# A change to a kernel

A Trainium2 kernel in raw Bass. Each change is traced through the code before it is run; then its result is given, and at the end why.

## The inputs

From the reference program:

~~~python
D_MODEL = 2048
BATCH = 1
SEQ = 256
DEPTH = 1
HEAD_DIM = 128
N_HEADS = D_MODEL // HEAD_DIM
N_HEADS_SB = N_HEADS // 2
N_HEADS_DIL = N_HEADS - N_HEADS_SB
D_SB = N_HEADS_SB * HEAD_DIM
D_DIL = N_HEADS_DIL * HEAD_DIM
QKV_WIDTH = 3 * (D_SB + D_DIL)
DILATED_BRANCHES = ((128, 1), (512, 4), (2048, 16))
QUERY_BLOCK = 128
D_FF = 5504
CONV_WIDTH = 3
ROPE_THETA = 10000.0
RMS_EPS = 1e-6
MIX_WIDTH = D_MODEL
LRU_WIDTH = MIX_WIDTH // 2
GMLP_WIDTH = MIX_WIDTH - LRU_WIDTH
IN_WIDTH = 2 * LRU_WIDTH + 2 * GMLP_WIDTH
LRU_HEADS = 8
LRU_HEAD_DIM = LRU_WIDTH // LRU_HEADS
CONV_WIDTH_2 = 4
CONV_LEFT = 2
LRU_C = 8.0
GMLP_HEADS = 8
GMLP_HEAD_DIM = GMLP_WIDTH // GMLP_HEADS
CHUNK = 128
PEER_HEADS = 8
PEER_KEYS = 128
PEER_EXPERTS = PEER_KEYS * PEER_KEYS
PEER_TOPK = 16
PEER_QDIM = 256
PEER_HALF = PEER_QDIM // 2
PEER_BLOCK = 128
EPS = 1e-6
_drawn_inputs = setup_inputs
def setup_inputs(seed=0):
    out = dict(first_inputs(seed))
    for name, value in second_inputs(seed + 1).items():
        if name != "x":
            out[name + "_2"] = value
    return out
def setup_inputs(seed=0):
    import zlib
    import numpy as np
    out = dict(_drawn_inputs(seed))
    spreads = {}
    factors = {'mix_norm_g_2': 3.428,
     'lru_b_a_2': 32.302,
     'lru_b_x_2': 8.0,
     'gmlp_ln_g_2': 35.243,
     'gmlp_ln_b_2': 38.586,
     'ffn_norm_g_2': 30.168,
     'final_norm_g_2': 8.019,
     'conv_b_2': 2.908,
     'gmlp_b_s_2': 3.747}
    for name, (base, spread) in spreads.items():
        noise = np.random.default_rng([zlib.crc32(name.encode()), seed]).standard_normal(out[name].shape)
        drawn = base * np.exp(spread * noise) if base else spread * noise
        out[name] = __import__('jax').numpy.asarray(drawn.astype(out[name].dtype))
    for name, factor in factors.items():
        out[name] = (out[name] * factor).astype(out[name].dtype)
    return out
~~~

## The kernel

This version passes the check below. Parts that the changes do not touch are left out, as marked.

~~~python
import concourse.bass as bass
from concourse import mybir
import numpy as np
F32 = mybir.dt.float32
F32R = mybir.dt.float32r
U32 = mybir.dt.uint32
F16 = mybir.dt.float16
ALU = mybir.AluOpType
ACT = mybir.ActivationFunctionType
# ... lines 10 to 16 stand in the diff
NF = FF // 128
EPS = 1e-6
# ... lines 19 to 22 left out
NR, NQ, LA = 3, 8, 4
RANGES = [(0, 43), (43, 86), (86, 128)]
NI = 43
# ... lines 26 to 38 left out
P_U, P_VV = [], []
# ... lines 40 to 46 left out
def on_pool(u):
    g = 2 * u
    if P_IN <= g < P_WO2:
# ... lines 50 to 76 stand in the diff
        if name not in sems:
            sems[name] = nc.alloc_semaphore("s_" + name)
        return sems[name]
    def at(name, kb, shape, dt=F32):
        return nc.alloc_sbuf_tensor_at(name, shape, dt, offset=BASE + int(kb * KB))
    RA, RB, RC = 78, 110, 142
    x = at("x", 0, [128, 2, D])
    raw = [at(f"raw{i}", 16 + 8 * i, [128, 4, 512]) for i in range(NR)]
    hiR = at("hiR", 40, [128, NQ, 512], F32R)
    loR = at("loR", 56, [128, NQ, 512], F32R)
    ident = at("ident", 72, [128, 128])
# ... lines 88 to 90 left out
    lv = at("lv", 74.625, [128, 96])
    lz = at("lz", 75.125, [128, 96])
# ... lines 93 to 99 stand in the diff
    QK = at("QK", RC + 16, [128, 4, 2, T])
    am_sb = at("am_sb", RC + 24, [128, 384])
# ... lines 102 to 133 left out
    lT = [at(f"lT{i}", RC + 48.5 + 9 * i, [128, 2, T]) for i in range(2)]
    lQ = [at(f"lQ{i}", RC + 50.5 + 9 * i, [128, 2, T]) for i in range(2)]
# ... lines 136 to 159 stand in the diff
    skT = at("skT", o + 8, [128, 16, 128])
    sc = [at(f"sc{i}", o + 16 + i, [128, 2, 128]) for i in range(2)]
# ... lines 162 to 165 left out
    ixu = at("ixu", o + 23.25, [128, 2, 2, 8, 16], U32)
    pos = at("pos", o + 25.25, [128, 2, 8, 16], U32)
    io16 = at("io16", o + 26.25, [128, 16])
    eq = at("eq", o + 26.375, [128, 128, 16])
# ... lines 170 to 177 stand in the diff
        tiles += [A[name][i] for i in range(n)]
    for a, b in RANGES:
        tiles += [A["u"][i] for i in range(a, b)] + [A["v"][i] for i in range(a, b)]
# ... lines 181 to 190 left out
    def split_hi(e, g):
# ... lines 192 to 196 left out
        if g >= NQ:
            e.wait_ge(S("piece"), g - NQ + 2)
        e.copy(hiR[:, r:r + 2, :], raw[n % NR][:, q:q + 2, :]).then_inc(S("hi"), 1)
    def split_lo(e, g, pool=False):
        if g >= NP or g % 2 or on_pool(g // 2) != pool:
            return
        n, r, q = g // 4, g % NQ, g % 4
        e.wait_ge(S("hi"), g // 2 + 1)
        e.tensor_tensor(loR[:, r:r + 2, :], raw[n % NR][:, q:q + 2, :], hiR[:, r:r + 2, :].bitcast(F32),
                        ALU.subtract).then_inc(S("lo_pool" if pool else "lo_dve"), 1)
    def wait_piece(e, g):
        if on_pool(g // 2):
# ... lines 209 to 223 stand in the diff
        hi, lo = hiR[:, g % NQ, :], loR[:, g % NQ, :]
        for tb in range(2):
# ... lines 226 to 229 left out
        m.then_inc(S("piece"), 1)
# ... lines 231 to 237 left out
    def dve_norm_scale(e, i, q):
        if q == 0:
            e.wait_ge(S(norm_load[i][0]), norm_load[i][1])
        for tb in range(2):
            e.scalar_tensor_tensor(norm_tmp[i][:, tb, quarter(q)], x[:, tb, quarter(q)], norm_rs[i][:, tb:tb + 1],
                                   norm_gain[i][:, quarter(q)], ALU.mult, ALU.mult).then_inc(S("ntmp"), 1)
    def pe_norm_turn(e, i, q):
        for tb in range(2):
# ... lines 246 to 254 left out
        for tb in range(2):
# ... lines 256 to 259 left out
        for tb in range(2):
# ... lines 261 to 271 left out
    def act_root(e, n, ss):
        e.activation(ss[:, 2:4], ss[:, 0:2], ACT.Sqrt, bias=eps, scale=1.0 / D).then_inc(S("sqrt"), 1)
# ... lines 274 to 277 left out
    def dve_sum_parts(e, n, col):
        e.reduce_sum(st[:, col + 8:col + 10], st[:, col:col + 8].rearrange("p (a b) -> p a b", a=2),
                     AX.X).then_inc(S("part"), 1)
# ... lines 281 to 286 left out
    def dve_out_evac(e, i, fb, end):
        cs = quarter(fb)
        if fb == 0:
            e.wait_ge(S(out_load[i][0]), out_load[i][1])
        e.wait_ge(S("piece"), end)
# ... lines 292 to 296 left out
    def act_out_square(e, i, fb, end):
        for tb in (1, 0):
# ... lines 299 to 303 left out
            e.activation(out_junk[i][:, tb, :], bank[out_banks[i][fb][tb]][:, :], ACT.Square,
                         accum_out=st[:, c:c + 1]).then_inc(S("fsq"), 1)
    def dve_branch(e, i):
# ... lines 307 to 311 left out
        for tb in range(2):
            for fb in range(4):
                cs = quarter(fb)
                e.scalar_tensor_tensor(x[:, tb, cs], out_fo[i][:, tb, cs], st[:, col + 12 + tb:col + 13 + tb],
                                       x[:, tb, cs], ALU.mult, ALU.add).then_inc(S("xb"), 1)
# ... lines 317 to 319 left out
    def act_branch(e, i):
        col = out_col[i]
        e.wait_ge(S("part"), 1 + 2 * i)
        act_root(e, 1 + 2 * i, st[:, col + 8:col + 14])
        for tb in range(2):
            for fb in range(4):
                e.wait_ge(S("xb"), 8 * i + 4 * tb + fb + 1)
                c = col + 16 + 4 * tb + fb
                e.activation(out_fo[i][:, tb, quarter(fb)], x[:, tb, quarter(fb)], ACT.Square,
                             accum_out=st[:, c:c + 1]).then_inc(S("xsq"), 1)
        e.wait_ge(S("part"), 2 + 2 * i)
# ... lines 331 to 402 left out
    def act_attention(e, s):
        j, left = divmod(s - 4, 4)
# ... lines 405 to 785 left out
        for tb in range(2):
# ... lines 787 to 807 left out
    def act_layer_norm(e, s):
        for tb in range(2):
            d = s - 2 * tb
            if d == 3:
                e.wait_ge(S("ln_c"), tb + 1)
                for i in range(2):
                    jk = (lR if i == 0 else lI)[tb][:, :, :].rearrange("p a t -> p (a t)")
                    e.activation(jk, gv[:, tb, quarter(i)], ACT.Square, accum_out=ln(tb, 4 + i)).then_inc(S("ln_sq"), 1)
# ... lines 816 to 818 left out
    def pool_layer_norm(e, s):
        for tb in range(2):
            if s - 2 * tb == 9:
# ... lines 822 to 824 left out
                e.tensor_tensor(gv[:, tb, :], gv[:, tb, :], lnb[:, :], ALU.add).then_inc(S("ln_out"), 1)
# ... lines 826 to 828 left out
    def pe_choice(e, s):
# ... lines 830 to 842 left out
        for n in range(2):
            if s - (DEC0 + DECP * n) == 13:
# ... lines 845 to 847 left out
                else:
                    e.wait_ge(S("sel"), 1)
# ... lines 850 to 852 left out
    def act_choice(e, s):
        c, d = divmod(s - 4, 4)
        if d == 0 and 0 <= c < 16:
            e.wait_ge(S("piece"), P_Q + 4 * c + 4)
            e.copy(qT[c][:, :], bank[c % 4][:, 0:T]).then_inc(S("qT"), 1)
        h, d = divmod(s - TK0, TKP)
        if d == 1 and 0 <= h < 8:
            for tb in range(2):
# ... lines 861 to 863 left out
                e.copy(sc[tb][:, :, :].rearrange("p a b -> p (a b)"), bank[4 + tb][:, 0:T]).then_inc(S("tk_cp"), 1)
        for n, tb in enumerate((1, 0)):
# ... lines 866 to 869 left out
            elif d == 14:
                e.wait_ge(S("d_tr"), n + 1)
                for i in range(2):
                    e.copy(selb[:, i, half(tb)], bank[4][:, i * 128:(i + 1) * 128]).then_inc(S("sel_ij"), 1)
                e.mul(selb[:, 2, half(tb)], bank[4][:, 256:384], 4096.0).then_inc(S("sel_g"), 1)
    def dve_choice(e, s):
        lo8, hi8 = slice(0, 8), slice(8, 16)
        chains = [(0, 0), (0, 1), (1, 0), (1, 1)]
        for h in range(8):
# ... lines 879 to 898 left out
            elif d == 7:
                for tb in range(2):
                    e.tensor_tensor(cand[tb][:, :, :], v16[tb][:, 0, :].unsqueeze(2).to_broadcast([128, 16, 16]),
                                    v16[tb][:, 1:2, :].to_broadcast([128, 16, 16]), ALU.add).then_inc(S("tk"), 1)
# ... lines 903 to 922 left out
        for n, tb in enumerate((1, 0)):
            d = s - (DEC0 + DECP * n)
            pa, pb, xi, xj, I_, J_, e1, g_ = fl
# ... lines 926 to 930 left out
            if d == 0:
# ... lines 932 to 938 stand in the diff
                e.wait_ge(S("dec"), 16 * n + 2)
                e.tensor_copy(pa[:, :], pu).then_inc(S("dec"), 1)
                e.wait_ge(S("dec"), 16 * n + 3)
                e.scalar_tensor_tensor(pb[:, :], pa[:, :], -16.0, pb[:, :], ALU.mult, ALU.add).then_inc(S("dec"), 1)
# ... lines 943 to 955 left out
            elif d in (3, 6):
                e.wait_ge(S("dec"), 16 * n + (7 if d == 3 else 11))
                e.reduce_sum((I_ if d == 3 else J_)[:, :], eq[:, :, :], AX.X).then_inc(S("dec"), 1)
            elif d == 7:
                e.tensor_tensor(v2(e1), bv, bv[:, :, 0:1].to_broadcast([128, 8, 16]), ALU.subtract).then_inc(S("dec"), 1)
            elif d == 9:
                e.wait_ge(S("d_exp"), n + 1)
                e.reduce_sum(sm, v2(e1), AX.X).then_inc(S("dec"), 1)
                e.wait_ge(S("dec"), 16 * n + 14)
                e.reciprocal(rc, sm).then_inc(S("dec"), 1)
# ... lines 966 to 986 stand in the diff
    def dve_gates(e, r, s):
        i0, i1 = RANGES[r]
        ni = i1 - i0
        for n in gate_at(r, s):
            k, v = NG * r + n, n % 2
            ts = slice(4 * n, 4 * n + 4)
            if k == 0:
                e.wait_ge(S("sel"), 2)
# ... lines 995 to 999 left out
            e.tensor_tensor(OI[v][:, :, 0:ni], selb[:, 0, ts].unsqueeze(2).to_broadcast([128, 4, ni]),
                            ioh[:, None, i0:i1].to_broadcast([128, 4, ni]), ALU.is_equal).then_inc(S("g_oi"), 1)
# ... lines 1002 to 1005 left out
    def pe_gates(e, r, s):
        ni = RANGES[r][1] - RANGES[r][0]
        for n in gate_at(r, s - 2):
            k, v, b = NG * r + n, n % 2, u_bank(r) + 2 + n % 2
            e.wait_ge(S("g_og"), k + 1)
            if n >= 2:
                e.wait_ge(S("g_ev"), k - 1)
# ... lines 1013 to 1017 left out
    def act_gates(e, r, s):
        ni = RANGES[r][1] - RANGES[r][0]
        for n in gate_at(r, s - 3):
            k, b = NG * r + n, u_bank(r) + 2 + n % 2
# ... lines 1022 to 1164 stand in the diff
            pe_norm_turn(e, 0, q)
        for fb in range(4):
# ... lines 1167 to 1181 left out
        for n, (fb, k) in enumerate(WO_ORDER):
# ... lines 1183 to 1207 left out
        for fb in range(4):
# ... lines 1209 to 1217 left out
        for fb in range(2):
# ... lines 1219 to 1234 left out
        for fb in range(4):
# ... lines 1236 to 1250 left out
        for c in range(16):
# ... lines 1252 to 1255 left out
            for q in range(4):
                if c == 0:
                    e.wait_ge(S("nlo"), 24 + 2 * q + 2)
                stationary(e, P_Q + 4 * c + q, q, XA, bank[c % 4][:, 0:T])
                pe_choice(e, 4 * c + q)
        for r, (i0, i1) in enumerate(RANGES):
# ... lines 1262 to 1290 stand in the diff
        e.activation(tmp0[:, 0, :], x[:, 0, :], ACT.Square, accum_out=ss[:, 0:1]).then_inc(S("x0sq"), 1)
        split_hi(e, 0)
# ... lines 1293 to 1312 left out
        for n in range(64):
            split_hi(e, P_WO + n + LA)
            act_attention(e, 128 + n)
            for fb, end in ((0, 30), (1, 31), (2, 47)):
                if n == end + 1:
# ... lines 1318 to 1320 left out
                    e.wait_ge(S("piece"), P_WO + end + 1)
                    act_out_square(e, 0, fb, P_WO + end + 1)
        e.wait_ge(S("piece"), P_UP)
# ... lines 1324 to 1331 left out
        for n in range(4 * NF):
            split_hi(e, P_DN + n + LA)
            act_ffn(e, 8 * NF + n)
            if n % NF == 0 and n:
                e.wait_ge(S("piece"), P_DN + n)
                act_out_square(e, 1, n // NF - 1, P_DN + n)
        e.wait_ge(S("piece"), P_GV)
# ... lines 1339 to 1358 left out
        e.wait_ge(S("part"), 5)
# ... lines 1360 to 1365 left out
        for r, (i0, i1) in enumerate(RANGES):
            n = 4 * (i1 - i0)
            for s in range(n):
# ... lines 1369 to 1392 stand in the diff
        pair = (2 * (fb % 2), 2 * (fb % 2) + 1)
        e.wait_ge(S("piece"), P_V + 16 * fb + 16)
        for tb in range(2):
            e.copy(vt[:, tb, quarter(fb)], bank[pair[tb]][:, :]).then_inc(S("vt"), 1)
    def act_gv(e, fb):
        e.wait_ge(S("piece"), P_GV + 16 * fb + 16)
        for tb in range(2):
            e.activation(gv[:, tb, quarter(fb)], bank[2 * fb + tb][:, :], ACT.Gelu_apprx_tanh).then_inc(S("gv"), 1)
    def act_x2_square(e, fb):
        for tb in range(2):
            e.wait_ge(S("x2"), 2 * fb + tb + 1)
            if fb:
# ... lines 1405 to 1418 stand in the diff
        e.memset(cst[:, 1:2], 1.0).then_inc(S("cst"), 1)
        e.wait_ge(S("x1"), 16)
        e.scalar_tensor_tensor(tmp0[:, 1, :], x[:, 1, :], 1.0, x[:, 1, :], ALU.mult, ALU.mult,
                               accum_out=ss[:, 1:2]).then_inc(S("x1sq"), 1)
# ... lines 1423 to 1483 left out
        for r, (i0, i1) in enumerate(RANGES):
            n = 4 * (i1 - i0)
            for s in range(n):
# ... lines 1487 to 1518 stand in the diff
        for tb in range(2):
            e.tensor_tensor(x[:, tb, quarter(fb)], x[:, tb, quarter(fb)], bank[2 * (fb % 2) + tb][:, :],
                            ALU.add).then_inc(S("x2"), 1)
    def dve_lambda(e, i):
# ... lines 1523 to 1529 left out
        if n == 0:
            e.tensor_scalar(z2, e_, 2.0, None, ALU.add).then_inc(S("lam"), 1)
# ... lines 1532 to 1537 left out
        elif n == 4:
            e.tensor_scalar(pl, z2, 1.0 / 17, 1.0 / 15, ALU.mult, ALU.add).then_inc(S("lam"), 1)
        elif 5 <= n < 19:
            if n % 2:
                e.tensor_tensor(pl, pl, z2, ALU.mult).then_inc(S("lam"), 1)
            else:
                e.tensor_scalar(pl, pl, 1.0 / (13 - (n - 6)), None, ALU.add).then_inc(S("lam"), 1)
# ... lines 1545 to 1548 left out
        elif n == 21:
            e.scalar_tensor_tensor(sp_, pl, 2.0, sp_, ALU.mult, ALU.add).then_inc(S("lam"), 1)
# ... lines 1551 to 1554 left out
    def pool_program(e):
# ... lines 1556 to 1566 left out
        for n in range(64):
            split_lo(e, P_WO2 + n + LA, True)
# ... lines 1569 to 1584 stand in the diff
        load(e, "x0", x[:, 0, :], A["x"][0])
        load(e, "x1", x[:, 1, :], A["x"][1])
        load(e, "gp", gp[:, :], A["g_pre_mix"].partition_broadcast(128))
# ... lines 1588 to 1593 left out
        for n in range(NR, NT):
# ... lines 1595 to 1604 left out
            elif n == P_DN // 4 + 4:
                e.wait_ge(S("piece"), P_DN)
                load(e, "ffn_const", g3[:, :], A["g_post_ffn"].partition_broadcast(128))
                load(e, "ffn_const", g4[:, :], A["g_mix2"].partition_broadcast(128))
            elif n == P_GV // 4 + 4:
                e.wait_ge(S("piece"), P_GV)
# ... lines 1611 to 1617 left out
            elif n == P_WO2 // 4 + 7:
                e.wait_ge(S("gm_lo"), 8)
                load(e, "peer_const", g5[:, :], A["g_ffn2"].partition_broadcast(128))
                load(e, "peer_const", skT[:, :, :], A["skT"])
                load(e, "peer_const", io16[:, :], A["iota"][0:16].partition_broadcast(128))
                load(e, "peer_const", ioh[:, :], A["iota_h"].partition_broadcast(128))
# ... lines 1624 to 1637 stand in the diff
                        e.wait_ge(S("gates"), 2 * p + i + 1)
                        load(e, f"lw{i}", lw[i][:, :, :], A["lw"][2 * p + 2 + i])
# ... lines 1640 to 1646 stand in the diff
    act_program(nc.scalar)
    dve_program(nc.vector)
    pool_program(nc.gpsimd)
def _constants():
# ... lines 1651 to 1659 left out
    for window, dil in ((128, 1), (512, 4), (2048, 16)):
        same = (qq - kk) % dil == 0
        dist = (qq - kk) // dil
# ... lines 1663 to 1668 stand in the diff
    cos, sin = np.cos(ang).T, np.sin(ang).T
    c["cosT"] = np.concatenate([cos, cos], 0)
    c["sinT"] = np.concatenate([-sin, sin], 0)
# ... lines 1672 to 1685 left out
def kernel(**inputs):
    import concourse.bacc as _bacc
    from concourse.bass_utils import run_bass_kernel_spmd as _run
    I = {n: np.asarray(a) for n, a in inputs.items()}
# ... lines 1690 to 1717 left out
    a["w_in2"] = _stat(np.concatenate(blocks, 1))
    a["w_out2"] = _mov(I["w_out_2"][0], [(fb, k) for fb in range(4) for k in WO2_ORDER])
    a["w_q"] = _stat(I["peer_w_q_2"][0])
# ... lines 1721 to 1729 stand in the diff
                       0).transpose(1, 2, 0, 3)
    c8 = lambda v: v.reshape(-1, 8, 128).transpose(2, 0, 1).reshape(128, -1)
    a["lv"] = np.concatenate([c8(I["conv_w_2"][0]), c8(I["conv_b_2"][0]), c8(I["lru_b_a_2"][0]),
# ... lines 1733 to 1744 left out
~~~

## The check

Each version is built for the chip and then run in the instruction-level simulator with its race detector on. The run must end, and the outputs must be finite and agree with the reference within bounds. A version can fail by a data race, a semaphore race, a deadlock, NaN or inf, wrong values, a read of memory that it has not written, or a refusal by the build. The simulator fills memory that was never written with NaN and refuses most reads of bytes that still belong to an earlier tile.

## Change 1, to the kernel above

~~~diff
--- before.py
+++ after.py
@@ -10,7 +10,7 @@
 AX = mybir.AxisListType
 D = 2048
 T = 256
-TS = 64
+TS = 32
 TD = T - TS
 KC = D // 128
 FF = 5504
@@ -50,27 +50,25 @@
         return u % 6 == 0
     if P_Q <= g < P_U[0]:
         return u % 3 == 0
-    for r, (a, b) in enumerate(RANGES):
-        if P_U[r] <= g < P_VV[r]:
-            return u % 2 == 0
-        if P_VV[r] <= g < P_VV[r] + 4 * (b - a):
-            return u % 3 == 0
     return False
 LO_COUNT, _n = [], {True: 0, False: 0}
 for _u in range(NP // 2):
     _n[on_pool(_u)] += 1
     LO_COUNT.append((_n[False], _n[True]))
-ROWS = TS
-SLOT = {90 + int(6.9 * k): k for k in range(2 * ROWS + 1)}
-LAST_SLOT = max(SLOT)
+ROWS = 128 * TS // 128
+NROW = 2 * ROWS
+PLACES = [P_U[r] + 4 + 10 * k for r in (1, 2) for k in range((16, 15)[r - 1])]
+PLACES += [P_VV[r] + NI + 3 + int(3.5 * k) for r in range(3) for k in range((36, 36, 26)[r])]
+SLOT = {p - P_U[0]: k for k, p in enumerate(sorted(PLACES))}
+assert len(SLOT) == 2 * NROW + 1
 def half(tb):
     return slice(tb * 128, (tb + 1) * 128)
 def quarter(fb):
     return slice(fb * 512, (fb + 1) * 512)
 class Mat:
     def __init__(self, at, name, kb, n=KC):
-        self.h = at(name + "h", kb, [128, n, T], F32R)
-        self.l = at(name + "l", kb + n, [128, n, T], F32R)
+        self.hl = at(name, kb, [128, 2, n, T], F32R)
+        self.h, self.l = self.hl[:, 0, :, :], self.hl[:, 1, :, :]
 def build(nc, A, out):
     sems = {}
     def S(name):
@@ -93,7 +91,8 @@
     st = at("st", 75.5, [128, 256])
     eps, one = cst[:, 0:1], cst[:, 1:2]
     XA, XB = Mat(at, "XA", RA), Mat(at, "XB", RB)
-    bank = [nc.alloc_psum_tensor(f"ps{i}", [128, 512], F32) for i in range(8)]
+    ps = nc.alloc_psum_tensor("ps", [128, 8, 512], F32)
+    bank = [ps[:, i, :] for i in range(8)]
     gp = at("gp", RC, [128, D])
     tmp0 = at("tmpx", RB, [128, 2, D])
     vt = at("vt", RC, [128, 2, D])
@@ -136,24 +135,25 @@
     lX = [at(f"lX{i}", RC + 52.5 + 9 * i, [128, T]) for i in range(2)]
     gm = [at(f"gm{i}", RC + 62.5 + i, [128, T]) for i in range(2)]
     junk3 = at("junk3", RB + 28, [128, 2, 512])
-    ring = [at(f"ring{i}", 8 * i, [128, D]) for i in range(2)]
+    ring = [at(f"ring{i}", 4 * i, [128, 1024]) for i in range(2)]
     SG = NI * TD / 256
-    S_, ah = at("S_", RB, [128, NI, TD]), at("ah", RB, [128, NI, TD], F32R)
-    G_, al = at("G_", RB + SG, [128, NI, TD]), at("al", RB + SG, [128, NI, TD], F32R)
+    S_, G_ = at("S_", RB, [128, NI, TD]), at("G_", RB + SG, [128, NI, TD])
+    hl = at("hl", RB, [128, 2, NI, TD], F32R)
+    ah, al = hl[:, 0, :, :], hl[:, 1, :, :]
     tmp3 = at("tmp4", RB, [128, 2, D])
     o = RB + 2 * SG
     OJ = [at(f"OJ{i}", o + i, [128, 4, 128], F16) for i in range(2)]
     OI = [at(f"OI{i}", o + 2 + 0.375 * i, [128, 4, NI], F16) for i in range(2)]
     OG = [at(f"OG{i}", o + 2.75 + 0.6875 * i, [128, 2, 4, NI], F16) for i in range(2)]
-    o = RB + 2 * SG + 6.25
+    o = RB + 2 * SG + 4.125
     selb = at("selb", o, [128, 4, T], F16)
     ioh = at("ioh", o + 2, [128, 128], F16)
     hrep, vsum = at("hrep", o + 2.25, [128, D]), at("vsum", o + 2.25, [128, D])
-    yT = at("yT", o + 10.25, [128, KC, TD])
-    idx = at("idx", o + 22.25, [128, ROWS], U32)
-    gs = at("gs", o + 22.5, [128, ROWS])
-    dots = at("dots", o + 22.75, [128, ROWS])
-    gated = at("gated", o + 23, [128, ROWS])
+    yT = [at("yT0", 8, [128, 8, TD]), at("yT1", o + 10.25, [128, 8, TD])]
+    idx = at("idx", 15, [128, ROWS, 2], U32)
+    gs = at("gs", 15.25, [128, ROWS])
+    dots = at("dots", 15.375, [128, ROWS, 2])
+    gated = at("gated", 15.625, [128, ROWS])
     o = RB + SG
     qT = [at(f"qT{i}", o - 16 + i, [128, T]) for i in range(16)]
     g5 = at("g5", o, [128, D])
@@ -170,8 +170,10 @@
     fl = [at(f"fl{i}", o + 34.375 + i / 2, [128, 128]) for i in range(8)]
     S_BUSY = int((SG - 16) * 256 / TD)
     xd = nc.dram_tensor("x_mid", [2, 128, D], F32)
+    xr = at("xr", RA, [128, 2, D])
     gf = at("gf", RA + 16, [128, D])
-    ot = at("ot", RA, [128, 2, D])
+    junk4 = at("junk4", RA + 24, [128, 3, 512])
+    sel4 = at("sel4", RA + 30, [128, 128])
     tiles = []
     for name, n in (("w_in_v", 16), ("w_in_qk", 32), ("w_out", 16), ("w_up", 86), ("w_down", 43), ("w_gv", 8),
                     ("w_in2", 24), ("w_out2", 16), ("w_q", 16)):
@@ -209,15 +211,25 @@
             e.wait_ge(S("lo_pool"), LO_COUNT[g // 2][1])
         else:
             e.wait_ge(S("lo_dve"), LO_COUNT[g // 2][0])
-    def stationary(e, g, q, X, dst, nt=T):
+    def experts_in(e, g, q, dst):
+        wait_piece(e, g)
+        hi, lo = hiR[:, g % NQ, :], loR[:, g % NQ, :]
+        both = dst[:, 0:2 * TD].rearrange("p (a t) -> p a t", a=2)
+        for j in range(4):
+            k = 4 * q + j
+            wh, wl = hi[:, j * 128:(j + 1) * 128], lo[:, j * 128:(j + 1) * 128]
+            e.matmul(both, wh, XA.hl[:, :, k, 0:TD], start=(k == 0), stop=False, skip_group_check=True)
+            m = e.matmul(dst[:, 0:TD], wl, XA.h[:, k, 0:TD], start=False, stop=(k == KC - 1), skip_group_check=True)
+        m.then_inc(S("piece"), 1)
+    def stationary(e, g, q, X, dst):
         wait_piece(e, g)
         hi, lo = hiR[:, g % NQ, :], loR[:, g % NQ, :]
         for j in range(4):
             k = 4 * q + j
             wh, wl = hi[:, j * 128:(j + 1) * 128], lo[:, j * 128:(j + 1) * 128]
-            e.matmul(dst, wh, X.h[:, k, 0:nt], start=(k == 0), stop=False)
-            e.matmul(dst, wh, X.l[:, k, 0:nt], start=False, stop=False)
-            m = e.matmul(dst, wl, X.h[:, k, 0:nt], start=False, stop=(k == KC - 1))
+            e.matmul(dst, wh, X.h[:, k, :], start=(k == 0), stop=False)
+            e.matmul(dst, wh, X.l[:, k, :], start=False, stop=False)
+            m = e.matmul(dst, wl, X.h[:, k, :], start=False, stop=(k == KC - 1))
         m.then_inc(S("piece"), 1)
     def moving(e, g, xh, xl, dsts, first, last):
         wait_piece(e, g)
@@ -932,7 +944,7 @@
                 e.wait_ge(S("tk"), 32 * 8)
                 if n:
                     e.wait_ge(S("sel"), 1)
-                    e.wait_ge(S("sp_ix"), 5)
+                    e.wait_ge(S("sp_ix"), 2 + 3 * (128 // TS))
                 e.tensor_copy(pb[:, :], pu).then_inc(S("dec"), 1)
                 e.wait_ge(S("dec"), 16 * n + 1)
                 e.tensor_scalar(pu, pu, 4, None, ALU.logical_shift_right).then_inc(S("dec"), 1)
@@ -966,21 +978,24 @@
                 e.wait_ge(S("dec"), 16 * n + 15)
                 e.tensor_tensor(v2(g_), v2(e1), rc.unsqueeze(2).to_broadcast([128, 8, 16]), ALU.mult).then_inc(S("dec"), 1)
             elif d == 10 and n == 0:
-                hi_, ids = slice(TD - 128, 128), xi
+                own, ids = slice(TD - 128, 128), xi
                 e.wait_ge(S("dec"), 16)
-                e.scalar_tensor_tensor(ids[hi_, :], I_[hi_, :], 128.0, J_[hi_, :], ALU.mult, ALU.add).then_inc(
+                e.scalar_tensor_tensor(ids[own, :], I_[own, :], 128.0, J_[own, :], ALU.mult, ALU.add).then_inc(
                     S("sp_ix"), 1)
                 e.wait_ge(S("sp_ix"), 1)
-                for j in range(2):
-                    ps, cs = slice(TS * j, TS * j + TS), slice(ROWS * j, ROWS * j + ROWS)
-                    e.tensor_copy(idx[ps, :], ids[hi_, cs]).then_inc(S("sp_ix"), 1)
-                    e.tensor_copy(gs[ps, :], g_[hi_, cs]).then_inc(S("sp_ix"), 1)
+                e.tensor_scalar(ids[own, :], ids[own, :], 2.0, None, ALU.mult).then_inc(S("sp_ix"), 1)
+                e.wait_ge(S("sp_ix"), 2)
+                for j in range(128 // TS):
+                    part, cs = slice(TS * j, TS * j + TS), slice(ROWS * j, ROWS * j + ROWS)
+                    e.tensor_copy(idx[part, :, 0], ids[own, cs]).then_inc(S("sp_ix"), 1)
+                    e.tensor_scalar(idx[part, :, 1], ids[own, cs], 1.0, None, ALU.add).then_inc(S("sp_ix"), 1)
+                    e.tensor_copy(gs[part, :], g_[own, cs]).then_inc(S("sp_ix"), 1)
             elif d == 14:
                 e.wait_ge(S("sel_g"), n + 1)
                 e.scalar_tensor_tensor(selb[:, 3, half(tb)], bank[4][:, 256:384], 4096.0, selb[:, 2, half(tb)],
                                        ALU.mult, ALU.subtract).then_inc(S("sel"), 1)
     GATE0 = [DEC0 + 2 * DECP + 2 - 4 * 16, 1, 1]
-    GATE_STEP = [2.3, 3.3, 3.2]
+    GATE_STEP = [2.0, 2.8, 2.7]
     NG = TD // 4
     def gate_at(r, s):
         return [n for n in range(NG) if GATE0[r] + int(GATE_STEP[r] * n) == s]
@@ -1022,143 +1037,181 @@
             e.wait_ge(S("g_mm"), k + 1)
             e.mul(G_[:, 0:ni, 4 * n:4 * n + 4], bank[b][:, 0:4 * ni].rearrange("p (t i) -> p i t", t=4),
                   1.0 / 4096).then_inc(S("g_ev"), 1)
-    def pool_act(e, r, p):
-        i, odd = divmod(p + 8, 2)
+    def act_u_part(e, r, s):
+        i, left = divmod(s - 5, 4)
         i0, i1 = RANGES[r]
-        if odd or not 0 <= i < i1 - i0:
+        if left or not 0 <= i < i1 - i0:
             return
-        e.wait_ge(S("s_gelu"), i0 + i + 1)
-        if i == 0:
-            e.wait_ge(S("g_ev"), NG * (r + 1))
-        e.tensor_tensor(G_[:, i, :], S_[:, i, :], G_[:, i, :], ALU.mult).then_inc(S("gated_s"), 1)
+        e.wait_ge(S("piece"), P_U[r] + 4 * i + 4)
+        if r == 0 and i == 0:
+            e.wait_ge(S("hrep"), 16 * (128 // TS))
+        elif r == 0 and i == S_BUSY:
+            e.wait_ge(S("sel"), 2)
+        e.copy(S_[:, i, :], bank[u_bank(r) + i % 2][:, TD:2 * TD]).then_inc(S("u_part"), 1)
+    def dve_u_sum(e, r, s):
+        i, left = divmod(s - 6, 4)
+        i0, i1 = RANGES[r]
+        if left or not 0 <= i < i1 - i0:
+            return
+        e.wait_ge(S("u_part"), i0 + i + 1)
+        e.tensor_tensor(S_[:, i, :], S_[:, i, :], bank[u_bank(r) + i % 2][:, 0:TD], ALU.add).then_inc(S("u_sum"), 1)
+    def act_gelu(e, r, s):
+        i, left = divmod(s - 8, 4)
+        i0, i1 = RANGES[r]
+        if left or not 0 <= i < i1 - i0:
+            return
+        e.wait_ge(S("u_sum"), i0 + i + 1)
+        e.activation(S_[:, i, :], S_[:, i, :], ACT.Gelu_apprx_tanh).then_inc(S("s_gelu"), 1)
+    def dve_gated(e, r, p):
+        i0, i1 = RANGES[r]
+        i = p + 12
+        if 0 <= i < i1 - i0 - 1:
+            todo = [i]
+        elif i == i1 - i0 + 1:
+            todo = [i1 - i0 - 1]
+        else:
+            return
+        for i in todo:
+            e.wait_ge(S("s_gelu"), i0 + i + 1)
+            if i == 0:
+                e.wait_ge(S("g_ev"), NG * (r + 1))
+            e.tensor_tensor(G_[:, i, :], S_[:, i, :], G_[:, i, :], ALU.mult).then_inc(S("gated_s"), 1)
     def act_act(e, r, p):
-        i, odd = divmod(p + 6, 2)
+        i = p + 9
         i0, i1 = RANGES[r]
-        if odd or not 0 <= i < i1 - i0:
+        if not 0 <= i < i1 - i0:
             return
         e.wait_ge(S("gated_s"), i0 + i + 1)
         e.copy(ah[:, i, :], G_[:, i, :]).then_inc(S("a_hi"), 1)
     def dve_act(e, r, p):
-        i, odd = divmod(p + 5, 2)
+        i = p + 7
         i0, i1 = RANGES[r]
-        if odd or not 0 <= i < i1 - i0:
+        if not 0 <= i < i1 - i0:
             return
         e.wait_ge(S("a_hi"), i0 + i + 1)
         e.tensor_tensor(al[:, i, :], G_[:, i, :], ah[:, i, :].bitcast(F32), ALU.subtract).then_inc(S("a_lo"), 1)
     def u_bank(r):
         return 4 * (r % 2)
-    def v_bank(r, h, b):
-        return (u_bank(r) + 4 * (1 - h)) % 8 + b
-    def experts_out(e, r, h, i, w):
+    def v_bank(r, f):
+        return (u_bank(r) + 4 * (1 - f % 2)) % 8
+    def experts_out(e, r, f, i):
         i0, i1 = RANGES[r]
-        g = P_VV[r] + 2 * (i1 - i0) * h + 2 * i + w
+        g = P_VV[r] + (i1 - i0) * f + i
         wait_piece(e, g)
         hi, lo = hiR[:, g % NQ, :], loR[:, g % NQ, :]
         for j in range(4):
-            c = 4 * w + j
             wh, wl = hi[:, j * 128:(j + 1) * 128], lo[:, j * 128:(j + 1) * 128]
-            dst = bank[v_bank(r, h, c // 2)][:, TD * (c % 2):TD * (c % 2) + TD]
-            e.matmul(dst, wh, ah[:, i, :], start=(i == 0 and c % 2 == 0), stop=False, skip_group_check=True)
-            e.matmul(dst, wh, al[:, i, :], start=False, stop=False, skip_group_check=True)
-            m = e.matmul(dst, wl, ah[:, i, :], start=False, stop=(i == i1 - i0 - 1), skip_group_check=True)
+            b = bank[v_bank(r, f) + j]
+            e.matmul(b[:, 0:2 * TD].rearrange("p (a t) -> p a t", a=2), wh, hl[:, :, i, :], start=(i == 0), stop=False,
+                     skip_group_check=True)
+            m = e.matmul(b[:, 0:TD], wl, hl[:, 0, i, :], start=False, stop=(i == i1 - i0 - 1), skip_group_check=True)
         m.then_inc(S("piece"), 1)
-    def v_sum(e, r, h, b, add):
-        n = 2 * (RANGES[r][1] - RANGES[r][0])
-        e.wait_ge(S("piece"), P_VV[r] + n * (h + 1) - (b < 2))
-        to = yT[:, 8 * h + 2 * b:8 * h + 2 * b + 2, :]
-        ps = bank[v_bank(r, h, b)][:, 0:2 * TD].rearrange("p (c t) -> p c t", c=2)
-        if add:
-            e.wait_ge(S("v_sum"), 8 * (r - 1) + 4 * h + b + 1)
-            e.tensor_tensor(to, to, ps, ALU.add).then_inc(S("v_sum"), 1)
+    def dve_v_sum(e, r, s):
+        f, d = divmod(s, RANGES[r][1] - RANGES[r][0])
+        if d != 1 or not 1 <= f <= 4:
+            return
+        f -= 1
+        e.wait_ge(S("piece"), P_VV[r] + (RANGES[r][1] - RANGES[r][0]) * (f + 1))
+        to = yT[f // 2][:, 4 * (f % 2):4 * (f % 2) + 4, :]
+        b = v_bank(r, f)
+        if r:
+            e.wait_ge(S("v_sum"), 8 * (r - 1) + 2 * f + 2)
+            e.tensor_tensor(to, to, ps[:, b:b + 4, 0:TD], ALU.add).then_inc(S("v_sum"), 1)
         else:
-            e.copy(to, ps).then_inc(S("v_sum"), 1)
-    def act_v_sum(e, r, s):
-        n = 2 * (RANGES[r][1] - RANGES[r][0])
-        for h in range(2):
-            for b in range(4):
-                if r == 0 and s == n * (h + 1) + 1 + b // 2:
-                    v_sum(e, r, h, b, False)
-    def dve_v_sum(e, r, s):
-        n = 2 * (RANGES[r][1] - RANGES[r][0])
-        for h in range(2):
-            for b in range(4):
-                if r and s == n * (h + 1) + 1 + b // 2:
-                    v_sum(e, r, h, b, True)
+            e.tensor_copy(to, ps[:, b:b + 4, 0:TD]).then_inc(S("v_sum"), 1)
+        e.wait_ge(S("v_sum"), 8 * r + 2 * f + 1)
+        e.tensor_tensor(to, to, ps[:, b:b + 4, TD:2 * TD], ALU.add).then_inc(S("v_sum"), 1)
+    def row_of(s):
+        k = SLOT.get(s, NROW)
+        return None if k == NROW else k - (k > NROW)
     def pool_rows(e, s):
-        k = SLOT.get(s - 1, -1)
+        m = row_of(s - 1)
         todo = []
-        if s == min(SLOT) - 16:
-            e.wait_ge(S("sp_ix"), 5)
+        if s == min(SLOT) - 14:
+            e.wait_ge(S("sp_ix"), 2 + 3 * (128 // TS))
             e.wait_ge(S("x_out"), 16)
             todo = [0, 1]
-        elif k >= 0 and k != ROWS:
-            m = k - (k > ROWS)
-            if m + 2 < 2 * ROWS:
-                e.wait_ge(S("sp_use"), m + 1)
-                todo = [m + 2]
+        elif m is not None and m + 2 < 2 * NROW:
+            e.wait_ge(S("sp_use"), m + 1)
+            todo = [m + 2]
         for m in todo:
-            e.indirect_dma_start(ring[m % 2][:, :], None, A["u_rows" if m < ROWS else "v_rows"],
-                                 bass.IndirectOffsetOnAxis(ap=idx[:, m % ROWS:m % ROWS + 1], axis=0)).then_inc(
+            e.indirect_dma_start(ring[m % 2][:, :], None, A["u_rows" if m < NROW else "v_rows"],
+                                 bass.IndirectOffsetOnAxis(ap=idx[:, m % NROW // 2, m % 2:m % 2 + 1], axis=0)).then_inc(
                 S(f"row{m % 2}"), 16)
     def act_rows(e, s):
-        if SLOT.get(s - 1) == ROWS:
-            e.wait_ge(S("sp_use"), ROWS)
-            e.activation(gated[:, :], dots[:, :], ACT.Gelu_apprx_tanh).then_inc(S("sp_gelu"), 1)
+        if SLOT.get(s - 1) == NROW:
+            e.wait_ge(S("sp_dot"), 1)
+            e.activation(gated[:, :], gated[:, :], ACT.Gelu_apprx_tanh).then_inc(S("sp_gelu"), 1)
     def dve_rows(e, s):
-        k = SLOT.get(s)
-        if k is not None and k < ROWS:
-            e.wait_ge(S(f"row{k % 2}"), 16 * (k // 2 + 1))
-            if k == 0:
-                e.wait_ge(S("hrep"), 32)
-            rg = ring[k % 2][:, :]
-            e.scalar_tensor_tensor(rg, rg, 1.0, hrep[:, :], ALU.mult, ALU.mult, accum_out=dots[:, k:k + 1]).then_inc(
-                S("sp_use"), 1)
-        elif k is not None and k > ROWS:
-            m, j = k - 1, k - 1 - ROWS
+        if SLOT.get(s - 2) == NROW:
+            e.wait_ge(S("sp_gelu"), 1)
+            e.wait_ge(S("sp_ix"), 2 + 3 * (128 // TS))
+            e.tensor_tensor(gated[:, :], gated[:, :], gs[:, :], ALU.mult).then_inc(S("sp_a"), 1)
+        m = row_of(s)
+        if m is not None:
             e.wait_ge(S(f"row{m % 2}"), 16 * (m // 2 + 1))
-            rg = ring[m % 2][:, :]
-            if j == 0:
+            rg, cs = ring[m % 2][:, :], slice(1024 * (m % 2), 1024 * (m % 2) + 1024)
+            j = m % NROW // 2
+            if m < NROW:
+                if m == 0:
+                    e.wait_ge(S("hrep"), 16 * (128 // TS))
+                e.scalar_tensor_tensor(rg, rg, 1.0, hrep[:, cs], ALU.mult, ALU.mult,
+                                       accum_out=dots[:, j, m % 2:m % 2 + 1]).then_inc(S("sp_use"), 1)
+            elif j == 0:
                 e.wait_ge(S("sp_a"), 1)
-                e.tensor_scalar(vsum[:, :], rg, gated[:, 0:1], None, ALU.mult).then_inc(S("sp_use"), 1)
+                e.tensor_scalar(vsum[:, cs], rg, gated[:, 0:1], None, ALU.mult).then_inc(S("sp_use"), 1)
             else:
-                e.wait_ge(S("sp_use"), m)
-                e.scalar_tensor_tensor(vsum[:, :], rg, gated[:, j:j + 1], vsum[:, :], ALU.mult, ALU.add).then_inc(
+                e.wait_ge(S("sp_use"), m - 1)
+                e.scalar_tensor_tensor(vsum[:, cs], rg, gated[:, j:j + 1], vsum[:, cs], ALU.mult, ALU.add).then_inc(
                     S("sp_use"), 1)
-        if SLOT.get(s - 3) == ROWS:
-            e.wait_ge(S("sp_gelu"), 1)
-            e.wait_ge(S("sp_ix"), 5)
-            e.wait_ge(S("sp_use"), ROWS)
-            e.tensor_tensor(gated[:, :], gated[:, :], gs[:, :], ALU.mult).then_inc(S("sp_a"), 1)
-    Y_Q = [144, 148]
-    def pe_y_turn(e, fq):
-        e.wait_ge(S("v_sum"), 16 + 2 * fq + 2)
-        if fq >= 2:
-            e.wait_ge(S("xacc"), 2 * (fq - 2) + 2)
+        if SLOT.get(s) == NROW:
+            e.wait_ge(S("sp_use"), NROW)
+            e.tensor_tensor(gated[:, :], dots[:, :, 0], dots[:, :, 1], ALU.add).then_inc(S("sp_dot"), 1)
+    Y_AT = [NI - 1 + 26 + (NI - 1) * f for f in range(3)]
+    ROWS_AT = Y_AT[2] - 8
+    SQUARE_AT = [ROWS_AT + 6, ROWS_AT + 9, ROWS_AT + 17]
+    def y_bank(f, tb):
+        return v_bank(2, f) + tb
+    def pe_y_turn(e, f):
+        e.wait_ge(S("v_sum"), 16 + 2 * f + 2)
+        if f >= 2:
+            e.wait_ge(S("sp_x"), 4)
         for tb, n in ((0, 128), (1, TD - 128)):
-            b = v_bank(2, 0, 2 * (fq % 2) + tb)
             for j in range(4):
-                m = e.transpose(bank[b][0:n, j * 128:(j + 1) * 128], yT[:, 4 * fq + j, 128 * tb:128 * tb + n], ident[:, :])
+                m = e.transpose(bank[y_bank(f, tb)][0:n, j * 128:(j + 1) * 128],
+                                yT[f // 2][:, 4 * (f % 2) + j, 128 * tb:128 * tb + n], ident[:, :])
             m.then_inc(S("y_tr"), 1)
-    def dve_y_sum(e, fq):
-        cs = quarter(fq)
+    def pe_rows_sum(e):
+        e.wait_ge(S("sp_use"), 2 * NROW)
+        e.wait_ge(S("end_const"), 48)
+        e.wait_ge(S("v_sum"), 16 + 6)
+        for f in range(4):
+            m = e.matmul(bank[v_bank(2, 2) + f][:, :], sel4[:, :], vsum[:, quarter(f)], start=True, stop=True)
+        m.then_inc(S("sp_sum"), 1)
+    def dve_rows_sum(e):
+        e.wait_ge(S("sp_sum"), 1)
+        own = slice(TD - 128, 128)
+        e.wait_ge(S("end_const"), 48)
+        for f in range(4):
+            e.tensor_tensor(xr[own, 1, quarter(f)], xr[own, 1, quarter(f)], bank[v_bank(2, 2) + f][own, :],
+                            ALU.add).then_inc(S("sp_x"), 1)
+    def dve_y_sum(e, f):
+        cs = quarter(f)
         for tb, n in ((0, 128), (1, TD - 128)):
-            b = v_bank(2, 0, 2 * (fq % 2) + tb)
-            e.wait_ge(S("y_tr"), 2 * fq + tb + 1)
-            e.tensor_tensor(x[0:n, tb, cs], x[0:n, tb, cs], bank[b][0:n, :], ALU.add).then_inc(S("xacc"), 1)
-    def dve_rows_sum(e):
-        e.wait_ge(S("x_in"), 16)
-        e.wait_ge(S("sp_use"), 2 * ROWS)
-        hi_ = slice(TD - 128, 128)
-        e.tensor_tensor(x[hi_, 1, :], x[hi_, 1, :], vsum[TS:2 * TS, :], ALU.add).then_inc(S("sp_x"), 1)
-        e.wait_ge(S("sp_x"), 1)
-        e.tensor_tensor(x[hi_, 1, :], x[hi_, 1, :], vsum[0:TS, :], ALU.add).then_inc(S("sp_x"), 1)
-    def act_x_square(e, fq):
+            e.wait_ge(S("y_tr"), 2 * f + tb + 1)
+            if f == 0:
+                e.wait_ge(S("end_const"), 48)
+            e.tensor_tensor(xr[0:n, tb, cs], xr[0:n, tb, cs], bank[y_bank(f, tb)][0:n, :], ALU.add).then_inc(
+                S("xacc"), 1)
+    def act_x_square(e, f):
         for tb in range(2):
-            e.wait_ge(S("xacc"), 2 * fq + tb + 1)
+            e.wait_ge(S("xacc"), 2 * f + tb + 1)
             if tb:
-                e.wait_ge(S("sp_x"), 2)
-            e.activation(ot[:, tb, quarter(fq)], x[:, tb, quarter(fq)], ACT.Square,
-                         accum_out=st[:, 120 + 4 * tb + fq:121 + 4 * tb + fq]).then_inc(S("xfsq"), 1)
+                e.wait_ge(S("sp_x"), 4)
+            if f:
+                e.wait_ge(S("xfsq"), 2 * f + tb - 1)
+            e.activation(junk4[:, tb, :], xr[:, tb, quarter(f)], ACT.Square,
+                         accum_out=st[:, 120 + 4 * tb + f:121 + 4 * tb + f]).then_inc(S("xfsq"), 1)
     def pe_program(e):
         e.wait_ge(S("ident"), 16)
         for q in range(4):
@@ -1262,29 +1315,36 @@
             n = i1 - i0
             for i in range(n):
                 if r and i == 0:
-                    e.wait_ge(S("v_sum"), 8 * r - 4)
+                    e.wait_ge(S("v_sum"), 8 * r - 2)
                 if r == 0 and i == 0:
                     e.wait_ge(S("qT"), 16)
                 if i >= 2:
-                    e.wait_ge(S("s_gelu"), i0 + i - 1)
+                    e.wait_ge(S("u_sum"), i0 + i - 1)
                 for q in range(4):
-                    stationary(e, P_U[r] + 4 * i + q, q, XA, bank[u_bank(r) + i % 2][:, 0:TD], TD)
+                    experts_in(e, P_U[r] + 4 * i + q, q, bank[u_bank(r) + i % 2])
                     if r == 0:
                         pe_choice(e, 64 + 4 * i + q)
                     pe_gates(e, r, 4 * i + q)
-            e.wait_ge(S("v_sum"), 8 * r)
-            e.wait_ge(S("s_gelu"), i1)
-            e.wait_ge(S("g_ev"), NG * (r + 1))
-            for h in range(2):
+            for f in range(4):
+                if f == 0:
+                    e.wait_ge(S("v_sum"), 8 * r)
+                elif f == 1:
+                    e.wait_ge(S("u_sum"), i1)
+                    e.wait_ge(S("g_ev"), NG * (r + 1))
+                else:
+                    e.wait_ge(S("v_sum"), 8 * r + 2 * f - 2)
+                    if r == 2:
+                        e.wait_ge(S("xacc"), 2 * f - 2)
                 for i in range(n):
-                    if h == 0:
+                    if f == 0:
                         e.wait_ge(S("a_lo"), i0 + i + 1)
-                    for w in range(2):
-                        experts_out(e, r, h, i, w)
-                        if r == 2 and 2 * n * h + 2 * i + w in Y_Q:
-                            pe_y_turn(e, Y_Q.index(2 * n * h + 2 * i + w))
-        for fq in range(2, 4):
-            pe_y_turn(e, fq)
+                    experts_out(e, r, f, i)
+                    for y in range(3):
+                        if r == 2 and n * f + i == Y_AT[y]:
+                            pe_y_turn(e, y)
+                    if r == 2 and n * f + i == ROWS_AT:
+                        pe_rows_sum(e)
+        pe_y_turn(e, 3)
     def act_program(e):
         ss = st[:, 0:6]
         e.wait_ge(S("x0"), 16)
@@ -1369,24 +1429,22 @@
                 split_hi(e, P_U[r] + s + LA)
                 if r == 0:
                     act_choice(e, 64 + s)
-                if r:
-                    act_v_sum(e, r - 1, P_U[r] - P_VV[r - 1] + s)
-                if s % 4 == 0 and s:
-                    act_gelu(e, r, i0 + s // 4 - 1)
+                act_u_part(e, r, s)
+                act_gelu(e, r, s)
                 act_gates(e, r, s)
                 act_act(e, r, s - n)
                 act_rows(e, P_U[r] - P_U[0] + s)
-            act_gelu(e, r, i1 - 1)
             for s in range(n):
                 split_hi(e, P_VV[r] + s + LA)
+                if s < 5:
+                    act_u_part(e, r, n + s)
+                    act_gelu(e, r, n + s)
                 act_act(e, r, s)
-                act_v_sum(e, r, s)
                 act_rows(e, P_VV[r] - P_U[0] + s)
-                for fq in range(2):
-                    if r == 2 and s == Y_Q[fq] + 8:
-                        act_x_square(e, fq)
-        for fq in range(2, 4):
-            act_x_square(e, fq)
+                for f in range(3):
+                    if r == 2 and s == SQUARE_AT[f]:
+                        act_x_square(e, f)
+        act_x_square(e, 3)
         e.wait_ge(S("part"), 6)
         act_root(e, 6, st[:, 128:134])
     def act_values(e, fb):
@@ -1405,14 +1463,6 @@
                 e.wait_ge(S("x2sq"), 2 * fb + tb - 1)
             e.activation(junk3[:, tb, :], x[:, tb, quarter(fb)], ACT.Square,
                          accum_out=st[:, 88 + 4 * tb + fb:89 + 4 * tb + fb]).then_inc(S("x2sq"), 1)
-    def act_gelu(e, r, i):
-        i0 = RANGES[r][0]
-        e.wait_ge(S("piece"), P_U[r] + 4 * (i - i0) + 4)
-        if i == 0:
-            e.wait_ge(S("hrep"), 32)
-        elif i == S_BUSY:
-            e.wait_ge(S("sel"), 2)
-        e.activation(S_[:, i - i0, :], bank[u_bank(r) + (i - i0) % 2][:, 0:TD], ACT.Gelu_apprx_tanh).then_inc(S("s_gelu"), 1)
     def dve_program(e):
         ss = st[:, 0:6]
         e.memset(cst[:, 0:1], EPS).then_inc(S("cst"), 1)
@@ -1487,32 +1537,36 @@
                 split_lo(e, P_U[r] + s + LA)
                 if r == 0:
                     dve_choice(e, 64 + s)
-                if r:
+                else:
                     dve_v_sum(e, r - 1, P_U[r] - P_VV[r - 1] + s)
+                dve_u_sum(e, r, s)
                 dve_gates(e, r, s)
+                dve_gated(e, r, s - n)
                 dve_act(e, r, s - n)
                 dve_rows(e, P_U[r] - P_U[0] + s)
             for s in range(n):
                 split_lo(e, P_VV[r] + s + LA)
+                if s < 4:
+                    dve_u_sum(e, r, n + s)
+                dve_gated(e, r, s)
                 dve_act(e, r, s)
-                dve_v_sum(e, r, s)
+                if s < n:
+                    dve_v_sum(e, r, s)
                 dve_rows(e, P_VV[r] - P_U[0] + s)
-                if r == 2 and s == Y_Q[0]:
+                if r == 2 and s == ROWS_AT + 3:
                     dve_rows_sum(e)
-                for fq in range(2):
-                    if r == 2 and s == Y_Q[fq] + 5:
-                        dve_y_sum(e, fq)
-        for b in range(4):
-            v_sum(e, 2, 1, b, True)
-        for fq in range(2, 4):
-            dve_y_sum(e, fq)
+                for f in range(3):
+                    if r == 2 and s == Y_AT[f] + 4:
+                        dve_y_sum(e, f)
+        dve_v_sum(e, 2, 4 * (RANGES[2][1] - RANGES[2][0]) + 1)
+        dve_y_sum(e, 3)
         e.wait_ge(S("xfsq"), 8)
         dve_sum_parts(e, 6, 120)
         dve_root(e, 6, st[:, 128:134])
-        e.wait_ge(S("gf"), 16)
+        e.wait_ge(S("end_const"), 48)
         for tb in range(2):
             for fb in range(4):
-                e.scalar_tensor_tensor(ot[:, tb, quarter(fb)], x[:, tb, quarter(fb)], st[:, 132 + tb:133 + tb],
+                e.scalar_tensor_tensor(xr[:, tb, quarter(fb)], xr[:, tb, quarter(fb)], st[:, 132 + tb:133 + tb],
                                        gf[:, quarter(fb)], ALU.mult, ALU.mult).then_inc(S("y_out"), 1)
     def dve_x2(e, fb):
         e.wait_ge(S("piece"), P_WO2 + 16 * fb + 16)
@@ -1569,16 +1623,8 @@
             pool_mixer(e, 96 + n)
         for s in range(64):
             split_lo(e, P_Q + s + LA, True)
-        for r, (i0, i1) in enumerate(RANGES):
-            n = 4 * (i1 - i0)
-            for s in range(n):
-                split_lo(e, P_U[r] + s + LA, True)
-                pool_act(e, r, s - n)
-                pool_rows(e, P_U[r] - P_U[0] + s)
-            for s in range(n):
-                split_lo(e, P_VV[r] + s + LA, True)
-                pool_act(e, r, s)
-                pool_rows(e, P_VV[r] - P_U[0] + s)
+        for s in range(P_VV[2] + 4 * (RANGES[2][1] - RANGES[2][0]) - P_U[0]):
+            pool_rows(e, s)
     def load(e, name, dst, src):
         e.dma_start(dst, src).then_inc(S(name), 16)
     def sp_program(e):
@@ -1624,14 +1670,13 @@
             elif n == P_Q // 4 + 4:
                 e.wait_ge(S("ntmp"), 32)
                 load(e, "x_out", xd.ap().rearrange("t p d -> p t d"), x[:, :, :])
-                for j in range(2):
+                for j in range(128 // TS):
                     load(e, "hrep", hrep[TS * j:TS * j + TS, :], tmp3[TD - 128:128, 1, :])
-            elif n == (P_U[0] + LAST_SLOT + LA) // 4 + 2:
-                e.wait_ge(S("sp_use"), 2 * ROWS)
-                load(e, "x_in", x[:, :, :], xd.ap().rearrange("t p d -> p t d"))
             elif n == P_VV[2] // 4 + 4:
                 e.wait_ge(S("piece"), P_VV[2])
-                load(e, "gf", gf[:, :], A["g_final"].partition_broadcast(128))
+                load(e, "end_const", gf[:, :], A["g_final"].partition_broadcast(128))
+                load(e, "end_const", sel4[:, :], A["sel4"])
+                load(e, "end_const", xr[:, :, :], xd.ap().rearrange("t p d -> p t d"))
             for p in range(3):
                 if n == P_IN // 4 + 6 * p + 10:
                     for i in range(2):
@@ -1640,7 +1685,7 @@
         for n in range(4):
             tb, cs = n // 2, slice(1024 * (n % 2), 1024 * (n % 2) + 1024)
             e.wait_ge(S("y_out"), 2 * n + 2)
-            e.dma_start(out[tb][:, cs], ot[:, tb, cs]).then_inc(S("out"), 16)
+            e.dma_start(out[tb][:, cs], xr[:, tb, cs]).then_inc(S("out"), 16)
         e.wait_ge(S("out"), 64)
     sp_program(nc.sync)
     pe_program(nc.tensor)
@@ -1663,6 +1708,7 @@
         count += same & (qq >= kk) & (dist <= window // dil)
     m = np.concatenate([count[0:128, 0:128], count[128:256, :]], 1)
     c["mul_dl"] = m
+    c["sel4"] = (TD - 128 + k % TS == q).astype(f)
     c["am_dl"] = np.where(m > 0, 0.0, NEG)
     inv = (np.float32(10000.0) ** (-np.arange(0, 128, 2, dtype=f) / f(128))).astype(f)
     ang = (np.arange(T, dtype=f)[:, None] * inv[None, :]).astype(f)
@@ -1721,9 +1767,10 @@
     a["u"] = np.ascontiguousarray(I["peer_u_2"][0].reshape(128, 128, KC, 128).transpose(0, 3, 2, 1)).reshape(
         128, 128, 2048)
     v = I["peer_v_2"][0].reshape(128, 128, 4, 512)
-    a["v"] = np.stack([v[i, :, 2 * h + w] for i0, i1 in RANGES for h in range(2) for i in range(i0, i1)
-                       for w in range(2)]).reshape(-1, 4, 128, 512).transpose(0, 2, 1, 3).reshape(128, 128, 2048)
-    a["u_rows"], a["v_rows"] = I["peer_u_2"][0], I["peer_v_2"][0]
+    a["v"] = np.stack([v[i, :, f] for i0, i1 in RANGES for f in range(4) for i in range(i0, i1)]).reshape(
+        -1, 4, 128, 512).transpose(0, 2, 1, 3).reshape(128, 128, 2048)
+    a["u_rows"] = I["peer_u_2"][0].reshape(-1, 1024)
+    a["v_rows"] = I["peer_v_2"][0].reshape(-1, 1024)
     a["skT"] = I["peer_sub_keys_2"][0].reshape(16, 128, 128).transpose(2, 0, 1)
     a["wsT"] = I["gmlp_w_s_2"][0].transpose(2, 0, 1)
     a["lw"] = np.stack([I["lru_w_a_2"][0][0], I["lru_w_a_2"][0][1], I["lru_w_x_2"][0][0], I["lru_w_x_2"][0][1]],
~~~

### Trace

1. Hunks in order.
- TS 64→32, so TD=224. `on_pool` loses its u/v ranges. ROWS=32, NROW=64, new SLOT places.
- `Mat` becomes one `hl` tensor; PSUM becomes one `ps` [128,8,512] with `bank` as views.
- `ring` halves to 4 KiB each; S_, G_ and hl grow; `yT0` goes to 8, `idx/gs/dots/gated` to 15..15.75; `xr`, `junk4`, `sel4` go in RA.
- `experts_in`; row ids doubled; gate steps; `u_part`, `u_sum`, gelu, gated, `experts_out`, `v_sum`.
- Row loop, y turns, `sel4` sum, loop bodies, SP loads, host arrays.

2. Slots. The places number 16+15+36+36+26=129=2*64+1, so the assertion holds. The smallest slot is 172+43+3=218. Gaps are at least 3, so the dot sum at s, the gelu at s+1 and the gate multiply at s+2 precede the next row. Slot k=NROW yields None in `row_of`; later ones give m=64..127. Row m waits 16*(m//2+1) on `row{m%2}`, and `sp_use` m+1 guards the reissue of m+2. This closes.

3. Space. SG=43*224/256=37.625, RB=110, RB+2*SG=185.25. OJ ends at 187.25, OI's slots at 188, OG's slots at 189.375, which is exactly o+4.125. selb ends at 191.375, ioh at 191.625, hrep at 199.625. yT1 holds 8*224*4=7168 bytes and ends at 206.625 KiB = 211584 bytes. The unchanged `gm[1]` ends at 142+62.5+2=206.5 KiB = 211456 bytes, so the top rises by 128 bytes. The Trainium skill's SBUF page gives about 208 KiB = 212992 usable; BASE is left out. No overflow shows. `fl[7]` ends at 186.0, under selb; it overlaps OJ, whose first gate write waits `sel` 2.

4. Does S_ collide with qT? qT starts at 147.625-16=131.625. S_BUSY=int(21.625*256/224)=24; S_ rows 0..23 end at 110+21=131. Row 24 waits `sel` 2. It also covers tmp3, for which ACT waits `hrep` 64, matching four loads. Closed.

5. `experts_in` writes columns 0:448 of one 512-column bank. k=0 has start, clearing the bank's bits; the `wl` matmul adds onto 0:224. ACT copies 224:448, then DVE adds 0:224 after `u_part`. PE reuses the bank after `u_sum` i0+i-1, the sum of tile i-2. `experts_out` has the same shape with `hl[:, :, i, :]`. The correction half never receives stop, but the PSUM page says `last_mm` has no observable effect, and the calls skip the group check. The arithmetic closes.

6. Activation timing. r=0, i=42: u_part at s=173 (VV s=1), u_sum at VV 2, gelu at VV 4, gated when p+12=44 (p=32), a_hi at p=33, a_lo at p=35; PE needs it at 42. For i=0: gated at p=-12, a_hi at -9, a_lo at -7. In r=0 the gated wait needs `g_ev` 56 at s=160, while the last DVE gate is issued at GATE0[0]+110. DEC0 and DECP are left out, so this cannot be placed. For r=1 the last gate is at 1+154=155 and its evacuation at 158; r=2 has 149 and 152, against gated at 156. Those two close.

7. v banks. r=0: f even uses 4..7, f odd 0..3. r=1 U uses 4..7 and waits `v_sum` 6, which is f=2 finished; its f=0 uses 0..3 and waits 8. DVE drains f at s=43(f+1)+1; for f=3, s=173 lands in the next U phase at s=1, handled there. For r=2, `dve_v_sum(e, 2, 169)` gives f=4, d=1. This closes.

8. Tail. n=42 for r=2; Y_AT=68,110,152 and ROWS_AT=144. Turn 0 uses banks 4,5, idle during f=1; f=2 (84) waits `xacc` 2. Turn 1 uses 0,1 during f=2; f=3 (126) waits `xacc` 4. The row sum at 144 uses 4..7 after `v_sum` 22 (drained at 127), and the last row is at slot 133. DVE adds at 147 and turn 2 at 152 waits `sp_x` 4. The operand partitions 96:128 are legal. The definitions of k and q for `sel4` are left out.

9. Is `xr` loaded before `xd` was written? SP waits only `piece` P_VV[2]. That piece follows PE waits on `v_sum` 8, whose last increment comes after DVE's first row at s=218. That row's DMA followed Pool's `e.wait_ge(S("x_out"), 16)`. The chain is complete, so this one closes.

10. Region 0..16 KiB. `x` is `at("x", 0, [128, 2, D])`, so tb 1 holds 8..16. SP issues `load(e, "x_out", xd..., x[:, :, :])`, which reads all of x on all partitions. New `idx` (15), `gs` (15.25), `dots` and `yT0` (8..15) lie within it. Who orders the first writes after that DMA's read?
- `e.tensor_copy(idx[part, :, 0], ids[own, cs])` is DVE at d=10, n=0. Its waits are `dec` 16, `sp_ix` 1 and `sp_ix` 2. None concerns `x_out`.
- Pool waits `x_out`, but directly after `e.wait_ge(S("sp_ix"), 2 + 3 * (128 // TS))`, that is 14, reached only once all idx and gs writes are done. Pool's chain therefore cannot come before them.
- `hrep` 64 is another semaphore for later DMAs on the same queue. The Trainium skill's DMA page says DMAs on one queue are not ordered and only the full completion increment shows completion.

11. Does `ntmp` help? SP waits `ntmp` 32 before issuing; that orders DVE's earlier work before the DMA, not the DMA before DVE's later writes. Before this change idx sat at o+22.25, away from x, and only `ring` reused x, covered by Pool's wait. So DVE's printed lines hold no wait on `x_out` itself ahead of the idx write.

12. yT0 is the second instance: DVE's first `e.tensor_copy(to, ps[:, b:b + 4, 0:TD])` is at VV s=44 (s=216), before the first row at 218, again with no `x_out` in DVE's past. `ring` still closes through Pool. An omitted DVE line waiting on `x_out` would cover both; no printed line needs one.

13. Row values. id*2 and id*2+1 reach 32767, exact in fp32; `u_rows` reshaped to 1024 columns matches, and the halves pair with `hrep[:, cs]`. dots halves are added, gelu applied, gs multiplied. Values close.

14. Weighing. The missing order between the `x_out` DMA's read of x and DVE's idx/gs writes is met first, in the choice phase, and stands on every schedule in the printed code. yT0 over x comes next. Lesser uncertainties are the unseen GATE0[0] (a possible stall at s=160) and BASE. The forecast is a data race in SBUF, probably reported at the idx write.

Verdict before the run: it fails with a data race (chance of passing: 27 in 100).

### Result

The version passed the check. It also gave the right result on a Trainium2 chip.

## Why change 1 passed

A near version read memory that it had not written, or went out of bounds:

~~~text
RuntimeError: Attempt to read data for sbuf tensor XAx_140 (id: 97) accessed memory that's potentially conflicting with
  - XAh_62 (line 79, 
~~~

From that version to this one (the hunks that bear on the fault; 7 others are left out):

~~~diff
--- before.py
+++ after.py
@@ -68,6 +68,6 @@
 class Mat:
     def __init__(self, at, name, kb, n=KC):
-        self.h = at(name + "h", kb, [128, n, T], F32R)
-        self.l = at(name + "l", kb + n, [128, n, T], F32R)
+        self.hl = at(name, kb, [128, 2, n, T], F32R)
+        self.h, self.l = self.hl[:, 0, :, :], self.hl[:, 1, :, :]
 def build(nc, A, out):
     sems = {}
@@ -136,5 +136,4 @@
     gm = [at(f"gm{i}", RC + 62.5 + i, [128, T]) for i in range(2)]
     junk3 = at("junk3", RB + 28, [128, 2, 512])
-    XAx = at("XAx", RA, [128, 2, KC, T], F32R)
     ring = [at(f"ring{i}", 4 * i, [128, 1024]) for i in range(2)]
     SG = NI * TD / 256
@@ -220,6 +219,6 @@
             k = 4 * q + j
             wh, wl = hi[:, j * 128:(j + 1) * 128], lo[:, j * 128:(j + 1) * 128]
-            e.matmul(both, wh, XAx[:, :, k, 0:TD], start=(k == 0), stop=False, skip_group_check=True)
-            m = e.matmul(dst[:, 0:TD], wl, XAx[:, 0, k, 0:TD], start=False, stop=(k == KC - 1), skip_group_check=True)
+            e.matmul(both, wh, XA.hl[:, :, k, 0:TD], start=(k == 0), stop=False, skip_group_check=True)
+            m = e.matmul(dst[:, 0:TD], wl, XA.h[:, k, 0:TD], start=False, stop=(k == KC - 1), skip_group_check=True)
         m.then_inc(S("piece"), 1)
     def stationary(e, g, q, X, dst):
~~~

`experts_in` reads the high and low halves of XA in one matmul, so one operand must cover both. The near version added a second tensor, `XAx = at("XAx", RA, ...)`, over bytes written as `XAh` and `XAl`. The simulator refused the read of `XAx_140`, naming `XAh_62` as conflicting. The rule comes from that message: in the simulator, most reads must go through the tensor under which the bytes were last written. Equal addresses are not enough.

The passing code allocates one `self.hl`, makes `self.h, self.l` its views, and reads `XA.hl[:, :, k, 0:TD]`. `ah` and `al` are likewise views of `hl`.

The other added orders also count out. `junk4` slot `tb` is reused after `xfsq` reaches `2 * f + tb - 1`, exactly its previous use. `pe_rows_sum` waits `v_sum` 22, so f=2 is drained before banks 4..7 are reused. Turn 2 waits `sp_x` 4 before writing banks 4 and 5. No run shows those edits' absence failing, because the near version stopped at the XA read.

No printed DVE line waits on `x_out` itself before the `idx` and `yT0` writes. The check and the chip run reported no fault there, without showing which edge protects them.

The trace in hindsight. Step 14 went wrong, and step 12's "no `x_out` in DVE's past" says more than the printed lines show. Step 10 said of the waits printed near the `idx` write, "None concerns `x_out`", which is true of those lines, and step 14 turned this into a missing order "on every schedule". The waits quoted do lack that edge, but DVE's stream is printed only in part, and ACT's `hrep` wait, which reaches DVE through `u_part`, was not followed, so the lines did not show a certain race. The passing result refutes a race that the checker reports.

No step visited the place that decides the near version. Step 1 recorded "`Mat` becomes one `hl` tensor", and step 5 checked columns, bits and flags for `experts_in`, yet neither asked under which tensor XA's bytes had been written. The printed `self.h, self.l = self.hl[:, 0, :, :], self.hl[:, 1, :, :]` together with `XA.hl[:, :, k, 0:TD]` closes it. Step 8's bank and slot counts, and step 6's last gate counts for r=1 and r=2, recount correctly.

To carry over. When a raw kernel fuses two operands into one access pattern, check that writers and reader use views of one allocated tensor, since the simulator refused a second name laid over the same bytes. Where a queue's stream is only partly printed, an edge not found there is an open question and not a certain race.
